# A change to a kernel

A Trainium2 kernel in raw Bass. Each change is traced through the code before it is run; then its result is given, and at the end why.

## The inputs

From the reference program:

~~~python
D_MODEL = 2048
BATCH = 1
SEQ = 256
DEPTH = 1
S5_GROUP_CH = 16
S5_STATE = 64
S5_WIDTH = D_MODEL
S5_GROUPS = S5_WIDTH // S5_GROUP_CH
DT_MIN = 1e-3
DT_MAX = 1e-1
DN_QK_HEADS = 16
DN_V_HEADS = 32
DN_HEAD_DIM = 128
DN_KEY_WIDTH = DN_QK_HEADS * DN_HEAD_DIM
DN_VALUE_WIDTH = DN_V_HEADS * DN_HEAD_DIM
DN_CONV_CH = 2 * DN_KEY_WIDTH + DN_VALUE_WIDTH
DN_CONV = 4
DN_CHUNK = 64
N_EXPERTS = 32
TOP_K = 4
D_EXPERT = 512
SWIGLU_LIMIT = 7.0
SWIGLU_ALPHA = 1.702
MOE_BLOCK = 128
DEEPNORM_ALPHA = (2 * DEPTH) ** 0.25
DEEPNORM_BETA = (8 * DEPTH) ** -0.25
LN_EPS = 1e-5
RMS_EPS = 1e-6
L2_EPS = 1e-6
S5_MAX_REAL = -1e-4
OFF_S5 = 0
OFF_QKV = OFF_S5 + S5_WIDTH
OFF_Z = OFF_QKV + DN_CONV_CH
OFF_BETA = OFF_Z + DN_VALUE_WIDTH
OFF_DECAY = OFF_BETA + DN_V_HEADS
OFF_GATE_S5 = OFF_DECAY + DN_V_HEADS
OFF_GATE_DN = OFF_GATE_S5 + D_MODEL
IN_COLS = OFF_GATE_DN + D_MODEL
kernel_name = 'hybrid_s5_gdn_moe_deepnorm'
~~~

The reference program's inputs, by name, type and shape:

~~~text
x: float32 [1, 256, 2048]
w_in: float32 [1, 2048, 18496]
dn_conv_w: float32 [1, 8192, 4]
dn_a_log: float32 [1, 32]
dn_dt_bias: float32 [1, 32]
dn_norm_w: float32 [1, 128]
w_dn_out: float32 [1, 4096, 2048]
s5_lam_re: float32 [1, 128, 64]
s5_lam_im: float32 [1, 128, 64]
s5_log_dt: float32 [1, 128]
s5_b_re: float32 [1, 128, 64, 16]
s5_b_im: float32 [1, 128, 64, 16]
s5_c_re: float32 [1, 128, 16, 64]
s5_c_im: float32 [1, 128, 16, 64]
s5_d: float32 [1, 128, 16]
w_glu_a: float32 [1, 2048, 2048]
w_glu_b: float32 [1, 2048, 2048]
w_mix_out: float32 [1, 2048, 2048]
ln1_g: float32 [1, 2048]
ln1_b: float32 [1, 2048]
w_router: float32 [1, 2048, 32]
b_router: float32 [1, 32]
w_gate: float32 [1, 32, 2048, 512]
b_gate: float32 [1, 32, 512]
w_up: float32 [1, 32, 2048, 512]
b_up: float32 [1, 32, 512]
w_down: float32 [1, 32, 512, 2048]
b_down: float32 [1, 32, 2048]
ln2_g: float32 [1, 2048]
ln2_b: float32 [1, 2048]
~~~

## The kernel

This version passes the check below. Parts that the changes do not touch are left out, as marked.

~~~python
import math
from contextlib import ExitStack
import concourse.bass as bass
from concourse import mybir
ALU = mybir.AluOpType
ACT = mybir.ActivationFunctionType
F32 = mybir.dt.float32
I32 = mybir.dt.int32
AX_X = mybir.AxisListType.X
P = 128
T = 256
MT = T // P
D = 2048
KD = D // P
SC = 256
RING = 3
H_V, H_QK = 32, 16
GROUPS = 8
GV, GQ = H_V // GROUPS, H_QK // GROUPS
LEVELS = 7
OFF_Q = 2048
OFF_K = OFF_Q + H_QK * P
OFF_V = OFF_K + H_QK * P
OFF_Z = OFF_V + H_V * P
OFF_BD = OFF_Z + H_V * P
OFF_GS5 = OFF_BD + 2 * H_V
OFF_GDN = OFF_GS5 + D
STEPS = 64
NCH = T // STEPS
NJ = 64
N_E, TOP_K, F_E = 32, 4, 512
KF = F_E // P
ALPHA = 2.0 ** 0.25
LIMIT, SW_ALPHA = 7.0, 1.702
LN_EPS, RMS_EPS, L2_EPS = 1e-5, 1e-6, 1e-6
TWO_PI = 2.0 * math.pi
TWO_PI_HI = 6.28125
TWO_PI_LO = TWO_PI - TWO_PI_HI
PI_SAFE = 3.1415925
S_GROUP = 0
S_U = S_GROUP + 6 * GROUPS
S_DN = S_U + 8
S_GLU = S_DN + 24
S_MIX = S_GLU + 24
U_USE = 2 * GROUPS
DN_USE = U_USE + 3
GLU_USE = DN_USE + 8
GS5_USE = U_USE + 2
MIX_USE = (GLU_USE + 8, GLU_USE + 8, GS5_USE + 8)
def build(nc, x, w_in, conv_w, a_log, dt_bias, norm_w, w_dn, lam_re, lam_im, log_dt, b_re, b_im, c_re, c_im,
          d_skip, w_glu_a, w_glu_b, w_mix, ln1_g, ln1_b, w_router, b_router, w_gate, b_gate, w_up, b_up,
          w_down, b_down, ln2_g, ln2_b, out):
    ds = bass.ds
    with ExitStack() as ctx:
        def sb(name, shape, dt=F32):
            return ctx.enter_context(nc.sbuf_tensor(name, shape, dt))
        def sem(name):
            return ctx.enter_context(nc.semaphore(name))
        ps = [ctx.enter_context(nc.psum_tensor(f"bank{i}", [P, 512], F32)) for i in range(8)]
        ident = sb("ident", [P, P])
        masks = sb("masks", [P, 8 * P])
        upper = masks[:, 0:P]
        ones = sb("ones", [P, P])
# ... lines 64 to 84 left out
        ARENA = 51000
        arena = sb("arena", [P, ARENA])
        def at(off, *dims):
            n = 1
            for d in dims:
                n *= d
            assert off + n <= ARENA, (off, dims)
            v = arena[:, off:off + n]
            if len(dims) == 1:
                return v
            names = "abcde"[:len(dims)]
            return v.rearrange(f"p ({' '.join(names)}) -> p {' '.join(names)}",
                               **{names[i]: dims[i] for i in range(1, len(dims))})
        ring = at(0, RING, KD, SC)
        XT = 12288
        xT = at(XT, KD, T)
        OT = 16384
        oT = at(OT, H_V, T)
        SH = 24576
# ... lines 104 to 116 left out
        R = at(SH + 7936, GV, P)
# ... lines 118 to 131 left out
        SS = at(SS0, STEPS + 1, 2, NJ)
        BT0 = SS0 + (STEPS + 1) * 2 * NJ
        BT = at(BT0, 2, KD, P)
        CT = at(BT0 + 4096, 2, KD, P)
        MG = BT0 + 8192
        mg = at(MG, KD, T)
        TM = MG + 4096
        Arr = at(TM, 2, NJ)
        Aim = at(TM + 128, 2, NJ)
        m1 = at(TM + 256, 2, NJ)
        m2 = at(TM + 384, 2, NJ)
# ... lines 143 to 154 left out
        h1 = at(SH, MT, D)
        acc = at(SH + 4096, MT, D)
        lnrow = at(XT, 2, D)
        h1T = at(XT, KD, T)
        GW = at(SH + 8192, KD, F_E)
        UW = at(SH + 16384, KD, F_E)
        DW = at(OT, KF, D)
# ... lines 162 to 166 left out
        brow = at(6144, 2, F_E)
        wr = at(7168, KD, N_E)
        ln2row = at(8192, 2, D)
        rt = at(TM, 8, MT, N_E)
        wt = rt[:, 0]
        rm = sb("rm", [P, 8, MT])
        wtT = at(TM + 512, T)[0:N_E]
        const_ready = sem("const_ready")
        load_free, scan_begun = sem("load_free"), sem("scan_begun")
        pro_loaded = sem("pro_loaded")
        slot_loaded = [sem(f"slot{i}_loaded") for i in range(RING)]
        bank_ready = [sem(f"bank{i}_ready") for i in range(3)]
        bank_taken = [sem(f"bank{i}_taken") for i in range(3)]
        xt_ready, xt_taken = sem("xt_ready"), sem("xt_taken")
        bd_ready, glog_ready, gcum_ready, prologue_done = (sem("bd_ready"), sem("glog_ready"), sem("gcum_ready"),
                                                           sem("prologue_done"))
        sp_in, sp_done, kd_in, kd_out = sem("sp_in"), sem("sp_done"), sem("kd_in"), sem("kd_out")
        s5_dve, s5_act, ln_act, rev_ready = sem("s5_dve"), sem("s5_act"), sem("ln_act"), sem("rev_ready")
# ... lines 185 to 198 left out
        s5_loaded, s5_tr, s5_trc, s5_step = sem("s5_loaded"), sem("s5_tr"), sem("s5_trc"), sem("s5_step")
        uch_ready = sem("uch_ready")
        bu_ready, bu_taken, chunk_filled, scan_done = (sem("bu_ready"), sem("bu_taken"), sem("chunk_filled"),
                                                       sem("scan_done"))
        y_ready, y_taken, gd_ready, merged_ready = sem("y_ready"), sem("y_taken"), sem("gd_ready"), sem("merged_ready")
        gelu_done = sem("gelu_done")
        glu_ready, glu_used = sem("glu_ready"), sem("glu_used")
        x_loaded, ln_loaded, ln_step = sem("x_loaded"), sem("ln_loaded"), sem("ln_step")
        h1_ready, ht_ready, ht_taken, logit_ready, wt_ready, wtt_ready, wtt_taken = (
            sem("h1_ready"), sem("ht_ready"), sem("ht_taken"), sem("logit_ready"), sem("wt_ready"),
            sem("wtt_ready"), sem("wtt_taken"))
        rt_loaded, rexp_in, rexp_out = sem("rt_loaded"), sem("rexp_in"), sem("rexp_out")
        bd2_ready, acc0_ready = sem("bd2_ready"), sem("acc0_ready")
        gw_loaded, uw_loaded, dw_loaded, brow_loaded = (sem("gw_loaded"), sem("uw_loaded"), sem("dw_loaded"),
                                                        sem("brow_loaded"))
        gate_done, gate_taken, up_done, up_taken = sem("gate_done"), sem("gate_taken"), sem("up_done"), sem("up_taken")
        sig_ready, hb_ready = sem("sig_ready"), sem("hb_ready")
        htr_ready, htr_taken = sem("htr_ready"), sem("htr_taken")
        dn_ready = [sem(f"down_bank{i}_ready") for i in range(2)]
        dn_taken = [sem(f"down_bank{i}_taken") for i in range(2)]
        ln2_loaded, out_ready, out_done = sem("ln2_loaded"), sem("out_ready"), sem("out_done")
        def in_rows(w):
            return w.rearrange("(p k) n -> p k n", k=KD)
        def tile_rows(w):
            return w.rearrange("(k p) n -> p k n", p=P)
        block = ctx.enter_context(nc.Block())
        @block.sync
        def _(sp):
# ... lines 227 to 231 left out
            sp.dma_start(normw, norm_w.rearrange("(p o) -> p o", o=1)).then_inc(pro_loaded, 16)
            def load_slot(buf, src, bank, taken):
                sp.wait_ge(bank_taken[bank], taken)
                sp.sem_inc(load_free, 1)
                sp.dma_start(ring[:, buf], src).then_inc(slot_loaded[buf], 16)
# ... lines 237 to 248 left out
            for c, cc in enumerate((c_re, c_im)):
                sp.dma_start(craw[:, c], cc.rearrange("(k a) q n -> (a q) k n", k=KD)).then_inc(s5_loaded, 16)
            sp.dma_start(dsk, d_skip.rearrange("(k a) q -> (a q) k", k=KD), allow_slow_non_contiguous=True).then_inc(s5_loaded, 16)
            with sp.Fori(0, 2) as q:
                for r in range(3):
# ... lines 254 to 266 left out
            sp.wait_ge(phase_done[2], 4)
            sp.dma_start(h1, x[0].rearrange("(m p) d -> p m d", p=P)).then_inc(x_loaded, 16)
            sp.dma_start(lnrow[:, 0], ln1_g.partition_broadcast(P)).then_inc(ln_loaded, 16)
            sp.dma_start(lnrow[:, 1], ln1_b.partition_broadcast(P)).then_inc(ln_loaded, 16)
            for r in range(1, 2):
                load_slot((S_MIX + r) % RING, tile_rows(w_mix[:, SC * r:SC * r + SC]), r, MIX_USE[r] + 1)
            with sp.Fori(0, 2) as q:
                for r in range(2, 5):
                    load_slot((S_MIX + r) % RING, tile_rows(w_mix[:, ds(768 * q + SC * r, SC)]), r % 3,
                              MIX_USE[r % 3] + r // 3 + 1 + q)
            def load_gate(e):
                sp.dma_start(GW.rearrange("p k n -> p (k n)"),
                             w_gate[ds(e, 1)].rearrange("o (p k) n -> p (o k n)", k=KD)).then_inc(gw_loaded, 16)
            def load_up(e):
                sp.dma_start(brow[:, 0], b_gate[ds(e, 1)].rearrange("o n -> (o n)").partition_broadcast(P)).then_inc(brow_loaded, 16)
                sp.dma_start(brow[:, 1], b_up[ds(e, 1)].rearrange("o n -> (o n)").partition_broadcast(P)).then_inc(brow_loaded, 16)
                sp.dma_start(UW.rearrange("p k n -> p (k n)"),
                             w_up[ds(e, 1)].rearrange("o (p k) n -> p (o k n)", k=KD)).then_inc(uw_loaded, 16)
            def load_down(e):
                sp.dma_start(DW.rearrange("p k n -> p (k n)"),
                             w_down[ds(e, 1)].rearrange("o (p k) n -> p (o k n)", k=KF)).then_inc(dw_loaded, 16)
            load_gate(0)
            sp.wait_ge(phase_done[3], 4)
            sp.dma_start(wr, w_router.rearrange("(p k) e -> p k e", k=KD)).then_inc(rt_loaded, 16)
            sp.dma_start(rt[:, 7, 0], b_router.partition_broadcast(P)).then_inc(rt_loaded, 16)
            sp.dma_start(rt[:, 7, 1], b_router.partition_broadcast(P)).then_inc(rt_loaded, 16)
            sp.dma_start(bdn[0:N_E, :], b_down).then_inc(rt_loaded, 16)
            load_up(0)
            sp.dma_start(ln2row[:, 0], ln2_g.partition_broadcast(P)).then_inc(ln2_loaded, 16)
            sp.dma_start(ln2row[:, 1], ln2_b.partition_broadcast(P)).then_inc(ln2_loaded, 16)
            with sp.Fori(0, N_E - 1) as e:
                sp.wait_ge(gate_done, e + 1)
                sp.sem_inc(load_free, 1)
                load_gate(e + 1)
                sp.wait_ge(dn_taken[1], 4 * e + 1)
                sp.sem_inc(load_free, 1)
                load_down(e)
                sp.wait_ge(up_taken, 2 * e + 2)
                sp.sem_inc(load_free, 1)
                load_up(e + 1)
            sp.wait_ge(dn_taken[1], 4 * N_E - 3)
            load_down(N_E - 1)
            for m in range(MT):
                sp.wait_ge(out_ready, m + 1)
                sp.dma_start(out[0, m * P:m * P + P, :], h1[:, m]).then_inc(out_done, 16)
            sp.wait_ge(out_done, 32)
        @block.gpsimd
        def _(pool):
# ... lines 315 to 349 left out
            pool.drain()
            g.tensor_scalar(halfmask[:, 0:1], halfmask[:, 1:2], -1.0, 1.0, ALU.mult, ALU.add).then_inc(const_ready, 1)
            with pool.Fori(0, GROUPS) as gi:
                for c in range(2):
# ... lines 354 to 374 left out
                g.tensor_tensor(qd.rearrange("p (b r) d -> p b r d", r=2),
                                qkT[:, 0, :, P:T].unsqueeze(2).to_broadcast([P, GQ, 2, P]),
                                Eg.rearrange("p (b r) d -> p b r d", r=2), ALU.mult)
                pool.drain()
                pool.sem_inc(aux_ready, 1)
            pool.sem_inc(phase_done[0], 1)
            pool.wait_ge(s5_step, 4)
            g.memset(SS[:, 0], 0.0)
            pool.drain()
            with pool.Fori(0, NCH) as ch:
                pool.wait_ge(chunk_filled, ch + 1)
                pool.sem_inc(scan_begun, 1)
                with pool.Fori(0, STEPS) as t:
                    prev = SS[:, ds(t, 1)].rearrange("p o c j -> p (o c) j")
                    cur = SS[:, ds(t + 1, 1)].rearrange("p o c j -> p (o c) j")
                    g.tensor_tensor(m1, Arr, prev, ALU.mult)
                    g.tensor_tensor(m2[:, 0], Aim[:, 0], SS[:, ds(t, 1), 1].rearrange("p o j -> p (o j)"), ALU.mult)
                    g.tensor_tensor(m2[:, 1], Aim[:, 1], SS[:, ds(t, 1), 0].rearrange("p o j -> p (o j)"), ALU.mult)
                    pool.drain()
                    g.tensor_tensor(m1, m1, m2, ALU.add)
                    pool.drain()
                    g.tensor_tensor(cur, cur, m1, ALU.add)
                    pool.drain()
                g.tensor_copy(SS[:, 0], SS[:, STEPS])
                pool.drain()
                pool.sem_inc(scan_done, 1)
            for i in (1, 2, 3):
                pool.sem_inc(phase_done[i], 1)
            pool.wait_ge(phase_done[2], 4)
            g.iota(rt[:, 4], pattern=[[0, MT], [-1, N_E]], base=N_E, channel_multiplier=0,
                   allow_small_or_imprecise_dtypes=True).then_inc(rev_ready, 1)
        @block.tensor
        def _(pe):
            mm, tr = nc.tensor.matmul, nc.tensor.transpose
            pe.wait_ge(pro_loaded, 96)
            pe.wait_ge(const_ready, 1)
            for i in range(8):
# ... lines 412 to 423 left out
            mm(ps[0][:, 0:64], upper, gl2, start=True, stop=True)
            mm(ps[0][:, 64:96], ones[:, :], glog[:, 0], start=True, stop=True).then_inc(gcum_ready, 1)
            pe.wait_ge(prologue_done, 1)
            def project(arrived, buf, bank, use, rhs):
                pe.wait_ge(slot_loaded[buf], arrived)
                pe.wait_ge(bank_taken[bank], use + 1)
                for ct in range(2):
                    for k in range(KD):
                        last = mm(ps[bank][:, ct * T:ct * T + T], ring[:, buf, k, ct * P:ct * P + P], rhs[:, k, :],
                                  start=k == 0, stop=k == KD - 1)
                last.then_inc(bank_ready[bank], 1)
            with pe.Fori(0, GROUPS) as g:
                for r in range(4):
# ... lines 437 to 452 left out
                for c in range(2):
                    pe.wait_ge(gu_ready, 2 * g + c + 1)
                    mm(ps[3 + 2 * c][:, :], ones[:, :], gU[:, c].rearrange("p a t -> p (a t)"),
                       start=True, stop=True).then_inc(gb_ready, 1)
                    for i in range(2):
                        for b in range(GQ):
# ... lines 459 to 510 left out
            def u_slot(s_div, r, use):
                project(16 * (s_div + 1), (S_U + r) % RING, r % 3, use, xT)
# ... lines 513 to 535 left out
            with pe.Fori(0, NCH) as ch:
# ... lines 537 to 547 left out
                for h in range(2):
                    project(16 * ((S_DN // RING + 1) + 2 * ch + h), S_DN % RING, 0, DN_USE + 2 * ch + h, xT)
                    pe.wait_ge(bank_taken[1], DN_USE + 2 * ch + h + 1)
                    for half in range(2):
                        buf = (S_DN + 1 + half) % RING
                        pe.wait_ge(slot_loaded[buf], 16 * ((S_DN + 1 + half) // RING + 1 + 2 * ch + h))
                        for ct in range(2):
                            for k in range(KD):
# ... lines 556 to 558 left out
                    last.then_inc(bank_ready[1], 1)
                pe.wait_ge(scan_done, ch + 1)
                pe.wait_ge(y_taken, ch + 1)
                for k in range(KD):
                    for i in range(4):
# ... lines 564 to 576 left out
            def mix_slot(s16, r, use):
                buf, bank = (S_MIX + r) % RING, 3 + r % 3
                pe.wait_ge(slot_loaded[buf], s16)
                pe.wait_ge(bank_taken[r % 3], use)
                for m in range(MT):
                    for k in range(KD):
                        last = mm(ps[bank][:, m * SC:m * SC + SC], mg[:, k, m * P:m * P + P], ring[:, buf, k, :],
                                  start=k == 0, stop=k == KD - 1)
                last.then_inc(bank_ready[r % 3], 1)
# ... lines 586 to 609 left out
            for m in range(MT):
                for n in range(4):
                    last = mm(ps[(2 + 4 * m + n) % 8][:, :], wtT[:, m * P:m * P + P], bdn[0:N_E, n * 512:n * 512 + 512],
                              start=True, stop=True)
            last.then_inc(bd2_ready, 1)
            pe.wait_ge(acc0_ready, 1)
            def gate(e):
                pe.wait_ge(gw_loaded, 16 * e + 16)
                pe.wait_ge(gate_taken, e + 1)
                for m in range(MT):
                    for k in range(KD):
                        last = mm(ps[m][:, :], h1T[:, k, m * P:m * P + P], GW[:, k, :], start=k == 0, stop=k == KD - 1)
                last.then_inc(gate_done, 1)
            def up(e):
                pe.wait_ge(uw_loaded, 16 * e + 16)
                for m in range(MT):
                    for k in range(KD):
                        last = mm(ps[2 + m][:, :], h1T[:, k, m * P:m * P + P], UW[:, k, :],
                                  start=k == 0, stop=k == KD - 1)
                last.then_inc(up_done, 1)
            def down(e):
                pe.wait_ge(hb_ready, e + 1)
                for m in range(MT):
                    for k in range(KF):
                        last = tr(ps[4 + m][:, k * P:k * P + P], hb[:, m, k::KF], ident[:, :])
                last.then_inc(htr_ready, 1)
                pe.wait_ge(htr_taken, e + 1)
                pe.wait_ge(dw_loaded, 16 * e + 16)
                for n in range(8):
                    pe.wait_ge(dn_taken[n % 2], 4 * e + n // 2 + 1)
                    for k in range(KF):
                        last = mm(ps[6 + n % 2][:, :], hT[:, k, (n // 4) * P:(n // 4) * P + P],
                                  DW[:, k, (n % 4) * 512:(n % 4) * 512 + 512], start=k == 0, stop=k == KF - 1)
                    last.then_inc(dn_ready[n % 2], 1)
            gate(0)
            up(0)
            with pe.Fori(1, N_E) as e:
                gate(e)
                down(e - 1)
                up(e)
            down(N_E - 1)
        @block.scalar
        def _(act):
            A = nc.scalar.activation
            for i in range(0, 8, 2):
                act.wait_ge(xt_ready, i + 1)
                nc.scalar.copy(xT[:, 2 * i:2 * i + 2, :], ps[i][:, :].rearrange("p (k t) -> p k t", k=2)).then_inc(xt_taken, 1)
            act.wait_ge(bd_ready, 1)
            bd = ps[0][:, 0:128].rearrange("p (m c) -> p m c", m=2)
# ... lines 659 to 671 left out
            with act.Fori(0, GROUPS) as g:
# ... lines 673 to 684 left out
                A(rn[:, 0:512], rn[:, 0:512], ACT.Exp, scale=-0.5, bias=lnq)
                A(rn[:, 512:1024], rn[:, 512:1024], ACT.Exp, scale=-0.5).then_inc(rn_ready, 1)
                act.wait_ge(tok_ready, g + 1)
                for c in range(2):
# ... lines 689 to 699 left out
                act.wait_ge(apply_pe, 6 * g + 2)
                nc.scalar.copy(Sst, ps[4][:, :].rearrange("p (a d) -> p a d", a=GV)).then_inc(apply_act, 1)
                act.wait_ge(apply_pe, 6 * g + 3)
                nc.scalar.copy(oT[:, ds(GV * g, GV), 0:P], ps[7][:, :].rearrange("p (a t) -> p a t", a=GV)).then_inc(apply_act, 1)
                act.wait_ge(apply_pe, 6 * g + 6)
                nc.scalar.copy(oT[:, ds(GV * g, GV), P:T], ps[6][:, :].rearrange("p (a t) -> p a t", a=GV)).then_inc(apply_act, 1)
                act.drain()
                A(sq.rearrange("p (a t) -> p a t", a=GV), oT[:, ds(GV * g, GV), :], ACT.Square).then_inc(osq_ready, 1)
# ... lines 708 to 710 left out
                act.drain()
                A(rn, rn, ACT.Exp, scale=-0.5).then_inc(orn_ready, 1)
            act.sem_inc(phase_done[0], 1)
            act.wait_ge(phase_done[0], 4)
            def take_u(bank, use, k):
                act.wait_ge(bank_ready[bank], use + 1)
                nc.scalar.copy(uT[:, k, :], ps[bank][:, :].rearrange("p (k t) -> p k t", k=2)).then_inc(bank_taken[bank], 1)
# ... lines 718 to 732 left out
            for n in range(0, 16):
# ... lines 734 to 736 left out
                if n >= 12:
                    A(dst, src, ACT.Copy, scale=-1.0).then_inc(s5_trc, 1)
                else:
                    nc.scalar.copy(dst, src).then_inc(s5_trc, 1)
            act.sem_inc(bu_taken, 1)
            view = SS[:, 1:STEPS + 1].rearrange("p t c (h k i) -> p h c i k t", h=2, i=4)
            with act.Fori(0, NCH) as ch:
                for c in range(2):
                    for kh in range(2):
                        act.wait_ge(bu_ready, 4 * ch + 2 * c + kh + 1)
                        for i in range(4):
                            nc.scalar.copy(view[:, kh, c, i], ps[4 + i][:, :].rearrange("p (k t) -> p k t", k=8))
# ... lines 749 to 751 left out
                for h in range(2):
                    act.wait_ge(bank_ready[0], DN_USE + 1 + 2 * ch + h)
                    act.wait_ge(merged_ready, 2 * ch + h + 1)
                    A(gdt, ps[0][:, :], ACT.Sigmoid)
                    act.drain()
                    act.sem_inc(bank_taken[0], 1)
                    act.sem_inc(gd_ready, 1)
            act.sem_inc(phase_done[1], 1)
            act.wait_ge(y_taken, NCH + 1)
            for i in range(4):
                last = A(uT[:, 4 * i:4 * i + 4], uT[:, 4 * i:4 * i + 4], ACT.Gelu_apprx_tanh)
            act.drain()
            act.sem_inc(gelu_done, 1)
            with act.Fori(0, 8) as c:
                act.wait_ge(glu_used, c + 1)
                act.wait_ge(bank_ready[1], GLU_USE + c + 1)
                A(ta, ps[1][:, :], ACT.Sigmoid).then_inc(bank_taken[1], 1)
                act.wait_ge(bank_ready[2], GS5_USE + 1 + c)
                A(tb, ps[2][:, :], ACT.Sigmoid).then_inc(bank_taken[2], 1)
                act.drain()
                act.sem_inc(glu_ready, 1)
# ... lines 773 to 782 left out
            for i in range(0, 8, 2):
                act.wait_ge(ht_ready, i + 1)
                nc.scalar.copy(h1T[:, 2 * i:2 * i + 2, :], ps[i][:, :].rearrange("p (k t) -> p k t", k=2)).then_inc(ht_taken, 1)
            for r in range(TOP_K):
                act.wait_ge(rexp_in, r + 1)
                A(rm[:, 4 + r], rm[:, 4 + r], ACT.Exp).then_inc(rexp_out, 1)
            def hidden(e):
                act.wait_ge(gate_taken, e + 2)
                A(sg, gb, ACT.Sigmoid, scale=SW_ALPHA).then_inc(sig_ready, 1)
            def turn(e):
                act.wait_ge(htr_ready, e + 1)
                for m in range(MT):
                    last = nc.scalar.copy(hT[:, :, m * P:m * P + P], ps[4 + m][:, :].rearrange("p (k t) -> p k t", k=KF))
                last.then_inc(htr_taken, 1)
            hidden(0)
            with act.Fori(1, N_E) as e:
                hidden(e)
                turn(e - 1)
            turn(N_E - 1)
            for m in range(MT):
                act.wait_ge(ln_step, MT + m + 1)
                v = stats[:, 50:51]
                A(v, v, ACT.Ln, bias=eps_ln)
                act.drain()
                A(v, v, ACT.Exp, scale=-0.5)
# ... lines 808 to 810 left out
        def _(dve):
            V = nc.vector
# ... lines 813 to 897 left out
                def by_head(v, width):
                    return v.unsqueeze(2).to_broadcast([P, GV, width])
# ... lines 900 to 993 left out
            for c in range(2):
                for g2 in range(2):
                    V.tensor_scalar(cwide[:, c, :, g2, :], craw[:, c], halfmask[:, g2:g2 + 1], None, ALU.mult)
            dve.drain()
            dve.sem_inc(s5_step, 1)
            dve.wait_ge(s5_trc, 16)
            dve.sem_inc(s5_step, 1)
            dve.sem_inc(y_taken, 1)
            dve.sem_inc(merged_ready, 1)
            with dve.Fori(0, NCH) as ch:
                V.tensor_copy(uch, uT[:, :, ds(STEPS * ch, STEPS)]).then_inc(uch_ready, 1)
                for h in range(2):
                    dve.wait_ge(bank_ready[1], DN_USE + 1 + 2 * ch + h)
                    dve.wait_ge(gd_ready, 2 * ch + h + 1)
                    V.tensor_tensor(mg[:, ds(4 * ch + 2 * h, 2), :], ps[1][:, :].rearrange("p (k t) -> p k t", k=2),
                                    gdt.rearrange("p (k t) -> p k t", k=2), ALU.mult)
                    dve.drain()
                    dve.sem_inc(bank_taken[1], 1)
                    dve.sem_inc(merged_ready, 1)
                dve.wait_ge(y_ready, ch + 1)
                for kh in range(2):
                    uv = uT[:, kh * 8:kh * 8 + 8, ds(STEPS * ch, STEPS)]
# ... lines 1016 to 1037 left out
            def take_mix(r, use, cols):
                dve.wait_ge(bank_ready[r % 3], use)
                hv = h1[:, :, cols]
                V.scalar_tensor_tensor(out=hv, in0=hv, scalar=ALPHA, in1=ps[3 + r % 3][:, :].rearrange("p (m n) -> p m n", m=2),
                                       op0=ALU.mult, op1=ALU.add)
                dve.drain()
                dve.sem_inc(bank_taken[r % 3], 1)
# ... lines 1045 to 1069 left out
                dve.wait_ge(ht_ready, i + 1)
                V.tensor_copy(h1T[:, 2 * i:2 * i + 2, :], ps[i][:, :].rearrange("p (k t) -> p k t", k=2)).then_inc(ht_taken, 1)
            lg, eq, oh, rev = rt[:, 1], rt[:, 2], rt[:, 3], rt[:, 4]
            dve.wait_ge(rt_loaded, 64)
            dve.wait_ge(logit_ready, 1)
            V.tensor_tensor(lg, ps[0][:, 0:MT * N_E].rearrange("p (m e) -> p m e", m=MT), rt[:, 7], ALU.add)
            V.memset(wt, 0.0)
            dve.wait_ge(rev_ready, 1)
            dve.drain()
            def wide(v):
                return v.unsqueeze(2).to_broadcast([P, MT, N_E])
            for r in range(TOP_K):
                V.tensor_reduce(rm[:, r], lg, AX_X, ALU.max)
                dve.drain()
# ... lines 1084 to 1088 left out
                dve.drain()
                V.tensor_reduce(rt[:, 5, :, 0:1].rearrange("p m o -> p (m o)"), eq, AX_X, ALU.max)
                dve.drain()
                V.tensor_tensor(oh, eq, rt[:, 5, :, 0:1].to_broadcast([P, MT, N_E]), ALU.is_equal)
                dve.drain()
                V.scalar_tensor_tensor(out=lg, in0=oh, scalar=-3.0e38, in1=lg, op0=ALU.mult, op1=ALU.add)
                dve.wait_ge(rexp_out, r + 1)
                V.tensor_tensor(oh, oh, wide(rm[:, 4 + r]), ALU.mult)
                dve.drain()
                V.tensor_tensor(wt, wt, oh, ALU.add)
                dve.drain()
            V.tensor_reduce(rm[:, 0], wt, AX_X, ALU.add)
            dve.drain()
            V.reciprocal(rm[:, 1], rm[:, 0])
# ... lines 1103 to 1106 left out
            dve.wait_ge(wtt_ready, 1)
            V.tensor_copy(wtT[:, :], ps[1][0:N_E, 0:T]).then_inc(wtt_taken, 1)
            dve.wait_ge(bd2_ready, 1)
            for m in range(MT):
                for n in range(4):
                    V.tensor_copy(acc[:, m, n * 512:n * 512 + 512], ps[(2 + 4 * m + n) % 8][:, :])
            dve.drain()
            dve.sem_inc(acc0_ready, 1)
            dve.sem_inc(gate_taken, 1)
            for b in range(2):
                dve.sem_inc(dn_taken[b], 1)
            def take_gate(e):
                dve.wait_ge(gate_done, e + 1)
                dve.wait_ge(brow_loaded, 32 * e + 32)
                for m in range(MT):
                    V.tensor_tensor(gb[:, m], ps[m][:, :], brow[:, 0], ALU.add)
                dve.drain()
                V.tensor_scalar(gb, gb, LIMIT, None, ALU.min)
                dve.drain()
                dve.sem_inc(gate_taken, 1)
            def take_up(e):
                dve.wait_ge(up_done, e + 1)
                for m in range(MT):
                    V.tensor_tensor(hb[:, m], ps[2 + m][:, :], brow[:, 1], ALU.add)
                dve.drain()
                dve.sem_inc(up_taken, 2)
                V.tensor_scalar(hb, hb, LIMIT, -LIMIT, ALU.min, ALU.max)
                dve.drain()
                V.scalar_tensor_tensor(out=hb, in0=hb, scalar=1.0, in1=gb, op0=ALU.add, op1=ALU.mult)
                dve.drain()
                dve.wait_ge(sig_ready, e + 1)
                for m in range(MT):
                    wcol = wt[:, m, ds(e, 1)] if not isinstance(e, int) else wt[:, m, e:e + 1]
                    V.scalar_tensor_tensor(out=hb[:, m], in0=hb[:, m], scalar=wcol, in1=sg[:, m],
                                           op0=ALU.mult, op1=ALU.mult)
                dve.drain()
                dve.sem_inc(hb_ready, 1)
            def add_down(e):
                for n in range(8):
                    av = acc[:, n // 4, (n % 4) * 512:(n % 4) * 512 + 512]
                    dve.wait_ge(dn_ready[n % 2], 4 * e + n // 2 + 1)
                    V.tensor_tensor(av, av, ps[6 + n % 2][:, :], ALU.add).then_inc(dn_taken[n % 2], 1)
            take_gate(0)
            take_up(0)
            with dve.Fori(1, N_E) as e:
                take_gate(e)
                add_down(e - 1)
                take_up(e)
            add_down(N_E - 1)
            dve.wait_ge(ln2_loaded, 32)
            dve.drain()
            for m in range(MT):
                V.scalar_tensor_tensor(out=h1[:, m], in0=h1[:, m], scalar=ALPHA, in1=acc[:, m], op0=ALU.mult, op1=ALU.add)
                dve.drain()
                norm(m, ln2row, MT + m)
                dve.sem_inc(out_ready, 1)
_INS = ['x', 'w_in', 'dn_conv_w', 'dn_a_log', 'dn_dt_bias', 'dn_norm_w', 'w_dn_out', 's5_lam_re', 's5_lam_im',
# ... lines 1164 to 1166 left out
def kernel(**inputs):
# ... lines 1168 to 1173 left out
    for name in _INS:
        a = _np.ascontiguousarray(inputs[name])
        arrays[f"in_{name}_dram"] = a
        ap = nc.dram_tensor(f"in_{name}_dram", a.shape, _mybir.dt.from_np(a.dtype), kind="ExternalInput").ap()
        args.append(ap if name == 'x' else ap[0])
    o = nc.dram_tensor("out_0_dram", (1, T, D), F32, kind="ExternalOutput").ap()
# ... lines 1180 to 1183 left out
~~~

## The check

Each version is built for the chip and then run in the instruction-level simulator with its race detector on. The run must end, and the outputs must be finite and agree with the reference within bounds. A version can fail by a data race, a semaphore race, a deadlock, NaN or inf, wrong values, a read of memory that it has not written, or a refusal by the build. The simulator fills memory that was never written with NaN and refuses most reads of bytes that still belong to an earlier tile. The race detector takes semaphore waits and drains, with what follows from them, as order. Queue order serves between TensorE's matmuls and transposes, except in the row-tile case below; on another engine it does not order a compute instruction's write after an earlier compute instruction's read, whatever the distance. It also counts as data races, when nothing orders them, two engines on one PSUM bank and 32-partition quadrant, reads included; two matmuls from different row tiles of one tiling mode into one bank and quadrant; and two Pool instructions in which different Q7 cores both read or both write the same 16 partitions, the cores being counted from each operand's start partition. A wait on an engine's compute instruction covers its earlier compute instructions. Most reads of SBUF or PSUM bytes last written under another tensor's name are refused, padding included.

## Change 1, to the kernel above

~~~diff
--- before.py
+++ after.py
@@ -31,6 +31,7 @@
 N_E, TOP_K, F_E = 32, 4, 512
 KF = F_E // P
 ALPHA = 2.0 ** 0.25
+CAP = 64
 LIMIT, SW_ALPHA = 7.0, 1.702
 LN_EPS, RMS_EPS, L2_EPS = 1e-5, 1e-6, 1e-6
 TWO_PI = 2.0 * math.pi
@@ -171,6 +172,17 @@
         wt = rt[:, 0]
         rm = sb("rm", [P, 8, MT])
         wtT = at(TM + 512, T)[0:N_E]
+        xg = at(2048, KD, CAP)
+        sgb = at(3072, F_E)
+        ssg = at(3584, F_E)
+        shb = at(4096, F_E)
+        shT = at(4608, KF, CAP)
+        pwT = at(4864, T)
+        ysb = at(0, D)
+        Psel = at(TM + 768, MT, CAP)
+        Pw = at(TM + 768 + MT * CAP, MT, CAP)
+        slots1 = at(TM + 768 + 2 * MT * CAP, CAP)
+        flag = sb("flag", [P, 1], I32)
         const_ready = sem("const_ready")
         load_free, scan_begun = sem("load_free"), sem("scan_begun")
         pro_loaded = sem("pro_loaded")
@@ -203,6 +215,11 @@
         y_ready, y_taken, gd_ready, merged_ready = sem("y_ready"), sem("y_taken"), sem("gd_ready"), sem("merged_ready")
         gelu_done = sem("gelu_done")
         glu_ready, glu_used = sem("glu_ready"), sem("glu_used")
+        sel_ready, pos_ready, flag_ready, upper_ready = (sem("sel_ready"), sem("pos_ready"), sem("flag_ready"),
+                                                         sem("upper_ready"))
+        p_built, xg_done, xg_taken, y_copied, sc_done, sc_taken, sdn_done = (
+            sem("p_built"), sem("xg_done"), sem("xg_taken"), sem("y_copied"), sem("sc_done"), sem("sc_taken"),
+            sem("sdn_done"))
         x_loaded, ln_loaded, ln_step = sem("x_loaded"), sem("ln_loaded"), sem("ln_step")
         h1_ready, ht_ready, ht_taken, logit_ready, wt_ready, wtt_ready, wtt_taken = (
             sem("h1_ready"), sem("ht_ready"), sem("ht_taken"), sem("logit_ready"), sem("wt_ready"),
@@ -294,18 +311,34 @@
             load_up(0)
             sp.dma_start(ln2row[:, 0], ln2_g.partition_broadcast(P)).then_inc(ln2_loaded, 16)
             sp.dma_start(ln2row[:, 1], ln2_b.partition_broadcast(P)).then_inc(ln2_loaded, 16)
-            with sp.Fori(0, N_E - 1) as e:
-                sp.wait_ge(gate_done, e + 1)
-                sp.sem_inc(load_free, 1)
-                load_gate(e + 1)
-                sp.wait_ge(dn_taken[1], 4 * e + 1)
-                sp.sem_inc(load_free, 1)
-                load_down(e)
-                sp.wait_ge(up_taken, 2 * e + 2)
-                sp.sem_inc(load_free, 1)
-                load_up(e + 1)
-            sp.wait_ge(dn_taken[1], 4 * N_E - 3)
-            load_down(N_E - 1)
+            sp.wait_ge(flag_ready, 1)
+            over = sp.value_load(flag[0:1, 0:1], min_val=0, max_val=1)
+            with sp.If(over < 1):
+                with sp.Fori(0, N_E - 1) as e:
+                    sp.wait_ge(gate_done, e + 1)
+                    sp.sem_inc(load_free, 1)
+                    load_gate(e + 1)
+                    sp.wait_ge(y_copied, 4 * e + 2)
+                    sp.sem_inc(load_free, 1)
+                    load_down(e)
+                    sp.wait_ge(up_taken, 2 * e + 2)
+                    sp.sem_inc(load_free, 1)
+                    load_up(e + 1)
+                sp.wait_ge(y_copied, 4 * N_E - 2)
+                load_down(N_E - 1)
+            with sp.If(over > 0):
+                with sp.Fori(0, N_E - 1) as e:
+                    sp.wait_ge(gate_done, e + 1)
+                    sp.sem_inc(load_free, 1)
+                    load_gate(e + 1)
+                    sp.wait_ge(dn_taken[1], 4 * e + 1)
+                    sp.sem_inc(load_free, 1)
+                    load_down(e)
+                    sp.wait_ge(up_taken, 2 * e + 2)
+                    sp.sem_inc(load_free, 1)
+                    load_up(e + 1)
+                sp.wait_ge(dn_taken[1], 4 * N_E - 3)
+                load_down(N_E - 1)
             for m in range(MT):
                 sp.wait_ge(out_ready, m + 1)
                 sp.dma_start(out[0, m * P:m * P + P, :], h1[:, m]).then_inc(out_done, 16)
@@ -378,31 +411,18 @@
                 pool.drain()
                 pool.sem_inc(aux_ready, 1)
             pool.sem_inc(phase_done[0], 1)
-            pool.wait_ge(s5_step, 4)
-            g.memset(SS[:, 0], 0.0)
-            pool.drain()
-            with pool.Fori(0, NCH) as ch:
-                pool.wait_ge(chunk_filled, ch + 1)
-                pool.sem_inc(scan_begun, 1)
-                with pool.Fori(0, STEPS) as t:
-                    prev = SS[:, ds(t, 1)].rearrange("p o c j -> p (o c) j")
-                    cur = SS[:, ds(t + 1, 1)].rearrange("p o c j -> p (o c) j")
-                    g.tensor_tensor(m1, Arr, prev, ALU.mult)
-                    g.tensor_tensor(m2[:, 0], Aim[:, 0], SS[:, ds(t, 1), 1].rearrange("p o j -> p (o j)"), ALU.mult)
-                    g.tensor_tensor(m2[:, 1], Aim[:, 1], SS[:, ds(t, 1), 0].rearrange("p o j -> p (o j)"), ALU.mult)
-                    pool.drain()
-                    g.tensor_tensor(m1, m1, m2, ALU.add)
-                    pool.drain()
-                    g.tensor_tensor(cur, cur, m1, ALU.add)
-                    pool.drain()
-                g.tensor_copy(SS[:, 0], SS[:, STEPS])
-                pool.drain()
-                pool.sem_inc(scan_done, 1)
             for i in (1, 2, 3):
                 pool.sem_inc(phase_done[i], 1)
             pool.wait_ge(phase_done[2], 4)
             g.iota(rt[:, 4], pattern=[[0, MT], [-1, N_E]], base=N_E, channel_multiplier=0,
-                   allow_small_or_imprecise_dtypes=True).then_inc(rev_ready, 1)
+                   allow_small_or_imprecise_dtypes=True)
+            g.iota(slots1, pattern=[[1, CAP]], base=1, channel_multiplier=0, allow_small_or_imprecise_dtypes=True)
+            g.memset(upper, 1.0)
+            pool.drain()
+            g.affine_select(out=upper, in_=upper, compare_op=ALU.is_ge, fill=0.0, base=0,
+                            pattern=[[1, P]], channel_multiplier=-1)
+            pool.drain()
+            pool.sem_inc(rev_ready, 1)
         @block.tensor
         def _(pe):
             mm, tr = nc.tensor.matmul, nc.tensor.transpose
@@ -613,6 +633,12 @@
                               start=True, stop=True)
             last.then_inc(bd2_ready, 1)
             pe.wait_ge(acc0_ready, 1)
+            sel = rt[:, 6]
+            mm(ps[2][:, 0:N_E], upper, sel[:, 0], start=True, stop=True)
+            mm(ps[2][:, N_E:2 * N_E], ones[:, :], sel[:, 0], start=True, stop=False)
+            mm(ps[2][:, N_E:2 * N_E], upper, sel[:, 1], start=False, stop=True)
+            mm(ps[2][:, 2 * N_E:3 * N_E], ones[:, :], sel[:, 0], start=True, stop=False)
+            mm(ps[2][:, 2 * N_E:3 * N_E], ones[:, :], sel[:, 1], start=False, stop=True).then_inc(pos_ready, 1)
             def gate(e):
                 pe.wait_ge(gw_loaded, 16 * e + 16)
                 pe.wait_ge(gate_taken, e + 1)
@@ -641,13 +667,75 @@
                         last = mm(ps[6 + n % 2][:, :], hT[:, k, (n // 4) * P:(n // 4) * P + P],
                                   DW[:, k, (n % 4) * 512:(n % 4) * 512 + 512], start=k == 0, stop=k == KF - 1)
                     last.then_inc(dn_ready[n % 2], 1)
-            gate(0)
-            up(0)
-            with pe.Fori(1, N_E) as e:
-                gate(e)
-                down(e - 1)
-                up(e)
-            down(N_E - 1)
+            def gather(e):
+                pe.wait_ge(p_built, e + 1)
+                if not isinstance(e, int):
+                    pe.wait_ge(sc_taken, 8 * e - 6)
+                for i in range(2):
+                    for k in range(8):
+                        for m in range(MT):
+                            last = mm(ps[i][:, k * CAP:k * CAP + CAP], h1[:, m, 8 * i + k::KD], Psel[:, m],
+                                      start=m == 0, stop=m == MT - 1)
+                    last.then_inc(xg_done, 1)
+            def expand(bank, w, loaded, e, done):
+                pe.wait_ge(loaded, 16 * e + 16)
+                for k in range(KD):
+                    last = mm(ps[bank][0:CAP, :], xg[:, k, :], w[:, k, :], start=k == 0, stop=k == KD - 1)
+                last.then_inc(done, 1)
+            def sgate(e):
+                pe.wait_ge(xg_taken, 2 * e + 2)
+                pe.wait_ge(gate_taken, e + 1)
+                expand(2, GW, gw_loaded, e, gate_done)
+            def sturn(e):
+                pe.wait_ge(hb_ready, e + 1)
+                for m in range(MT):
+                    tr(ps[4][0:CAP, 256 + m * P:256 + m * P + P], Pw[:, m], ident[:, :])
+                for k in range(KF):
+                    last = tr(ps[4][:, k * CAP:k * CAP + CAP], shb[0:CAP, k::KF], ident[0:CAP, 0:CAP])
+                last.then_inc(htr_ready, 1)
+            def sdown(e):
+                pe.wait_ge(htr_taken, e + 1)
+                pe.wait_ge(dw_loaded, 16 * e + 16)
+                pe.wait_ge(sc_taken, 8 * e + 4)
+                for n in range(4):
+                    pe.wait_ge(y_copied, 4 * e + n + 1)
+                    for k in range(KF):
+                        last = mm(ps[5 + n % 2][0:CAP, :], shT[:, k, :], DW[:, k, n * 512:n * 512 + 512],
+                                  start=k == 0, stop=k == KF - 1)
+                    last.then_inc(sdn_done, 1)
+            def scatter(e):
+                pe.wait_ge(y_copied, 4 * e + 6)
+                for n in range(8):
+                    pe.wait_ge(sc_taken, 8 * e + n + 1)
+                    last = mm(ps[(0, 1, 6, 7)[n % 4]][:, :], pwT[0:CAP, (n // 4) * P:(n // 4) * P + P],
+                              ysb[0:CAP, (n % 4) * 512:(n % 4) * 512 + 512], start=True, stop=True)
+                    last.then_inc(sc_done, 1)
+            def sparse(e):
+                gather(e)
+                sturn(e - 1)
+                sgate(e)
+                sdown(e - 1)
+                expand(3, UW, uw_loaded, e, up_done)
+                scatter(e - 1)
+            pe.wait_ge(flag_ready, 1)
+            over = pe.value_load(flag[0:1, 0:1], min_val=0, max_val=1)
+            with pe.If(over < 1):
+                gather(0)
+                sgate(0)
+                expand(3, UW, uw_loaded, 0, up_done)
+                with pe.Fori(1, N_E) as e:
+                    sparse(e)
+                sturn(N_E - 1)
+                sdown(N_E - 1)
+                scatter(N_E - 1)
+            with pe.If(over > 0):
+                gate(0)
+                up(0)
+                with pe.Fori(1, N_E) as e:
+                    gate(e)
+                    down(e - 1)
+                    up(e)
+                down(N_E - 1)
         @block.scalar
         def _(act):
             A = nc.scalar.activation
@@ -794,11 +882,40 @@
                 for m in range(MT):
                     last = nc.scalar.copy(hT[:, :, m * P:m * P + P], ps[4 + m][:, :].rearrange("p (k t) -> p k t", k=KF))
                 last.then_inc(htr_taken, 1)
-            hidden(0)
-            with act.Fori(1, N_E) as e:
-                hidden(e)
-                turn(e - 1)
-            turn(N_E - 1)
+            def sgather(e):
+                for i in range(2):
+                    act.wait_ge(xg_done, 2 * e + i + 1)
+                    nc.scalar.copy(xg[:, 8 * i:8 * i + 8, :], ps[i][:, :].rearrange("p (k t) -> p k t", k=8)).then_inc(xg_taken, 1)
+            def shidden(e):
+                act.wait_ge(gate_taken, e + 2)
+                A(ssg[0:CAP], sgb[0:CAP], ACT.Sigmoid, scale=SW_ALPHA).then_inc(sig_ready, 1)
+            def sturn(e):
+                act.wait_ge(htr_ready, e + 1)
+                nc.scalar.copy(shT, ps[4][:, 0:KF * CAP].rearrange("p (k t) -> p k t", k=KF))
+                nc.scalar.copy(pwT[0:CAP], ps[4][0:CAP, 256:512]).then_inc(htr_taken, 1)
+            def sdown(e):
+                for n in range(4):
+                    act.wait_ge(sdn_done, 4 * e + n + 1)
+                    nc.scalar.copy(ysb[0:CAP, n * 512:n * 512 + 512], ps[5 + n % 2][0:CAP, :]).then_inc(y_copied, 1)
+            act.wait_ge(flag_ready, 1)
+            over = act.value_load(flag[0:1, 0:1], min_val=0, max_val=1)
+            with act.If(over < 1):
+                act.sem_inc(y_copied, 2)
+                sgather(0)
+                shidden(0)
+                with act.Fori(1, N_E) as e:
+                    sgather(e)
+                    sturn(e - 1)
+                    shidden(e)
+                    sdown(e - 1)
+                sturn(N_E - 1)
+                sdown(N_E - 1)
+            with act.If(over > 0):
+                hidden(0)
+                with act.Fori(1, N_E) as e:
+                    hidden(e)
+                    turn(e - 1)
+                turn(N_E - 1)
             for m in range(MT):
                 act.wait_ge(ln_step, MT + m + 1)
                 v = stats[:, 50:51]
@@ -997,12 +1114,29 @@
             dve.drain()
             dve.sem_inc(s5_step, 1)
             dve.wait_ge(s5_trc, 16)
-            dve.sem_inc(s5_step, 1)
+            V.memset(SS[:, 0], 0.0)
+            dve.drain()
             dve.sem_inc(y_taken, 1)
             dve.sem_inc(merged_ready, 1)
             with dve.Fori(0, NCH) as ch:
                 V.tensor_copy(uch, uT[:, :, ds(STEPS * ch, STEPS)]).then_inc(uch_ready, 1)
+                dve.wait_ge(chunk_filled, ch + 1)
+                dve.sem_inc(scan_begun, 1)
                 for h in range(2):
+                    with dve.Fori(h * STEPS // 2, (h + 1) * STEPS // 2) as t:
+                        prev = SS[:, ds(t, 1)].rearrange("p o c j -> p (o c) j")
+                        cur = SS[:, ds(t + 1, 1)].rearrange("p o c j -> p (o c) j")
+                        V.tensor_tensor(m1, Arr, prev, ALU.mult)
+                        V.tensor_tensor(m2[:, 0], Aim[:, 0], SS[:, ds(t, 1), 1].rearrange("p o j -> p (o j)"), ALU.mult)
+                        V.tensor_tensor(m2[:, 1], Aim[:, 1], SS[:, ds(t, 1), 0].rearrange("p o j -> p (o j)"), ALU.mult)
+                        V.tensor_tensor(cur, cur, m1, ALU.add)
+                        dve.drain()
+                        V.tensor_tensor(cur, cur, m2, ALU.add)
+                        dve.drain()
+                    if h == 1:
+                        V.tensor_copy(SS[:, 0], SS[:, STEPS])
+                        dve.drain()
+                        dve.sem_inc(scan_done, 1)
                     dve.wait_ge(bank_ready[1], DN_USE + 1 + 2 * ch + h)
                     dve.wait_ge(gd_ready, 2 * ch + h + 1)
                     V.tensor_tensor(mg[:, ds(4 * ch + 2 * h, 2), :], ps[1][:, :].rearrange("p (k t) -> p k t", k=2),
@@ -1073,7 +1207,9 @@
             dve.wait_ge(rt_loaded, 64)
             dve.wait_ge(logit_ready, 1)
             V.tensor_tensor(lg, ps[0][:, 0:MT * N_E].rearrange("p (m e) -> p m e", m=MT), rt[:, 7], ALU.add)
+            sel = rt[:, 6]
             V.memset(wt, 0.0)
+            V.memset(sel, 0.0)
             dve.wait_ge(rev_ready, 1)
             dve.drain()
             def wide(v):
@@ -1092,7 +1228,9 @@
                 V.tensor_tensor(oh, eq, rt[:, 5, :, 0:1].to_broadcast([P, MT, N_E]), ALU.is_equal)
                 dve.drain()
                 V.scalar_tensor_tensor(out=lg, in0=oh, scalar=-3.0e38, in1=lg, op0=ALU.mult, op1=ALU.add)
+                V.tensor_tensor(sel, sel, oh, ALU.add)
                 dve.wait_ge(rexp_out, r + 1)
+                dve.drain()
                 V.tensor_tensor(oh, oh, wide(rm[:, 4 + r]), ALU.mult)
                 dve.drain()
                 V.tensor_tensor(wt, wt, oh, ALU.add)
@@ -1112,6 +1250,14 @@
                     V.tensor_copy(acc[:, m, n * 512:n * 512 + 512], ps[(2 + 4 * m + n) % 8][:, :])
             dve.drain()
             dve.sem_inc(acc0_ready, 1)
+            pos = rt[:, 5]
+            dve.wait_ge(pos_ready, 1)
+            V.tensor_copy(pos, ps[2][:, 0:MT * N_E].rearrange("p (m e) -> p m e", m=MT))
+            V.tensor_reduce(rm[:, 0, 0:1], ps[2][:, 2 * N_E:3 * N_E], AX_X, ALU.max)
+            dve.drain()
+            V.tensor_scalar(flag[:, :], rm[:, 0, 0:1], CAP + 0.5, None, ALU.is_gt)
+            dve.drain()
+            dve.sem_inc(flag_ready, 1)
             dve.sem_inc(gate_taken, 1)
             for b in range(2):
                 dve.sem_inc(dn_taken[b], 1)
@@ -1146,13 +1292,66 @@
                     av = acc[:, n // 4, (n % 4) * 512:(n % 4) * 512 + 512]
                     dve.wait_ge(dn_ready[n % 2], 4 * e + n // 2 + 1)
                     V.tensor_tensor(av, av, ps[6 + n % 2][:, :], ALU.add).then_inc(dn_taken[n % 2], 1)
-            take_gate(0)
-            take_up(0)
-            with dve.Fori(1, N_E) as e:
-                take_gate(e)
-                add_down(e - 1)
-                take_up(e)
-            add_down(N_E - 1)
+            def column(v, m, e):
+                return v[:, m, e:e + 1] if isinstance(e, int) else v[:, m, ds(e, 1)]
+            def select(e):
+                for m in range(MT):
+                    V.tensor_scalar(Psel[:, m], slots1, column(pos, m, e), column(sel, m, e), ALU.is_equal, ALU.mult)
+                dve.drain()
+                dve.sem_inc(p_built, 1)
+            def stake_gate(e):
+                dve.wait_ge(gate_done, e + 1)
+                dve.wait_ge(brow_loaded, 32 * e + 32)
+                V.tensor_tensor(sgb[0:CAP], ps[2][0:CAP, :], brow[0:CAP, 0], ALU.add)
+                dve.drain()
+                V.tensor_scalar(sgb[0:CAP], sgb[0:CAP], LIMIT, None, ALU.min)
+                dve.drain()
+                dve.sem_inc(gate_taken, 1)
+            def stake_up(e):
+                dve.wait_ge(up_done, e + 1)
+                V.tensor_tensor(shb[0:CAP], ps[3][0:CAP, :], brow[0:CAP, 1], ALU.add)
+                for m in range(MT):
+                    V.tensor_scalar(Pw[:, m], slots1, column(pos, m, e), column(wt, m, e), ALU.is_equal, ALU.mult)
+                dve.drain()
+                dve.sem_inc(up_taken, 2)
+                V.tensor_scalar(shb[0:CAP], shb[0:CAP], LIMIT, -LIMIT, ALU.min, ALU.max)
+                dve.drain()
+                V.scalar_tensor_tensor(out=shb[0:CAP], in0=shb[0:CAP], scalar=1.0, in1=sgb[0:CAP],
+                                       op0=ALU.add, op1=ALU.mult)
+                dve.drain()
+                dve.wait_ge(sig_ready, e + 1)
+                V.tensor_tensor(shb[0:CAP], shb[0:CAP], ssg[0:CAP], ALU.mult)
+                dve.drain()
+                dve.sem_inc(hb_ready, 1)
+            def add_scatter(e):
+                for n in range(8):
+                    av = acc[:, n // 4, (n % 4) * 512:(n % 4) * 512 + 512]
+                    dve.wait_ge(sc_done, 8 * e + n + 1)
+                    V.tensor_tensor(av, av, ps[(0, 1, 6, 7)[n % 4]][:, :], ALU.add).then_inc(sc_taken, 1)
+            over = dve.value_load(flag[0:1, 0:1], min_val=0, max_val=1)
+            with dve.If(over < 1):
+                dve.sem_inc(sc_taken, 4)
+                select(0)
+                stake_gate(0)
+                select(1)
+                stake_up(0)
+                with dve.Fori(1, N_E - 1) as e:
+                    stake_gate(e)
+                    select(e + 1)
+                    stake_up(e)
+                    add_scatter(e - 1)
+                stake_gate(N_E - 1)
+                stake_up(N_E - 1)
+                add_scatter(N_E - 2)
+                add_scatter(N_E - 1)
+            with dve.If(over > 0):
+                take_gate(0)
+                take_up(0)
+                with dve.Fori(1, N_E) as e:
+                    take_gate(e)
+                    add_down(e - 1)
+                    take_up(e)
+                add_down(N_E - 1)
             dve.wait_ge(ln2_loaded, 32)
             dve.drain()
             for m in range(MT):
~~~

### Trace

1. The diff, hunk by hunk.
 - Adds `CAP = 64`, arena views `xg`, `sgb`, `ssg`, `shb`, `shT`, `pwT`, `ysb` at columns 0 to 5120, `Psel`, `Pw`, `slots1` at TM+768 to TM+1088, `flag` (int32), and new semaphores.
 - SP: expert loads sit under `If(over < 1)` or `If(over > 0)`; the sparse form frees DW by `y_copied`.
 - Pool: the S5 scan is removed; `slots1` and a rebuilt `upper` are written before `rev_ready`.
 - PE: position matmuls in bank 2, then the sparse expert path on banks 0 to 7.
 - ACT: sparse copies and sigmoid.
 - DVE: takes the scan, builds `sel`, `pos` and `flag`, and runs the sparse path.

2. Scan order. Does anything wait on what left Pool? The removed waits are `s5_step` 4 and `chunk_filled`. DVE now runs `wait_ge(s5_trc, 16)`, memset of `SS[:, 0]`, drain, then per chunk `wait_ge(chunk_filled, ch + 1)`. Trip 0: `uch_ready` reaches 1, PE makes the Bu banks, ACT fills SS 1..64, DVE scans t = 0..31 and takes h = 0. ACT's h = 1 needs `merged_ready` 2, which DVE gives after h = 0. DVE then scans 32..63 and increments `scan_done` before waiting on `bank_ready[1]`. PE's two projections stand before its `scan_done` wait. No cycle in trip 0, and trips 1 to 3 repeat it. Other waiters on `s5_step` or `scan_begun` would be in omitted lines.

3. Scan hazards. The I4 instruction `V.tensor_tensor(cur, cur, m1, ALU.add)` reads `m1` with no drain since I1 wrote it. Is that a race? Two whole DVE instructions, the `m2` halves, lie between. The Trainium skill's VectorE page measures the stale read between consecutive ops and says one intervening DVE op removes it. The check's rule denies queue order to a write after a read, while this is a read after a write. `m2` is read only after a drain. The next trip's writes of `m1` and `m2` follow drains, as does the second write of `cur`. `SS[:, 0]` is copied after a drain. This remains the least certain access.

4. SS against other engines. ACT refills SS for ch+1 after `bu_ready`, whose PE instruction follows PE's `scan_done` wait and the y matmuls. The copy into `SS[:, 0]` drains before `scan_done`. Closed.

5. `upper` and positions. `affine_select` keeps j - p >= 0, so the matmul sums tokens p <= output token: an inclusive count from 1, matching `slots1` with base 1. Pool drains before `rev_ready`, DVE waits for it, and PE follows through `acc0_ready`. The three column groups in bank 2 run one after another; each `start=True` clears the bank's bits after the preceding group ended. Token tile 1 adds the full total of tile 0. DVE reads `pos` and the maximum after `pos_ready`, and drains before `flag_ready`. `flag` is 0 or 1 on all partitions.

6. `sel`. The memset is drained, `oh` is added before being scaled, and a drain now stands before the write of `oh`. Omitted lines 1084 to 1088 and 1103 to 1106 could touch `rt[:, 6]`; the printed ones do not.

7. Gather. Do the columns match the weights? `h1[:, m, 8*i+k::KD]` gives d = 16p + 8i + k, the `(p k)` order of `GW`. Output is [128, 64], eight per bank, 512 columns. For e = 1 the wait is `sc_taken` 2, with a seed of 4. For e = 16 it is 122: scatter 14's n = 5 gives 4 + 112 + 6 = 122, its last use of bank 1. For e = 31 it is 242, likewise from scatter 29. ACT's reads of banks 0 and 1 close through `xg_taken` in `sgate`.

8. Bank 6 serves both `sdown` and `scatter`. `sdown(e)` waits for `sc_taken` 8e+4, all earlier adds. Inside it, `y_copied` 4e+n+1 with seed 2 means copy n-2 is complete. `scatter(e)` waits 4e+6, all four copies. Its `sc_taken` 8e+n+1 frees the use four back, the same bank. Exact on first, middle and last trips.

9. Operand reuse.
 - `Psel`: `select(e+1)` follows `gate_done` e+1, behind gather e.
 - `Pw` and `shb`: `stake_up(e)` follows `up_done` e+1, issued after `sturn(e-1)`.
 - `pwT` and `shT`: ACT waits for `htr_ready`, a PE instruction behind scatter and sdown of the previous expert.
 - `ysb`: `sdown(e)` starts after the adds of e-1.
 - `sgb`: `sig_ready` covers ACT's read. `ssg`: ACT's next write waits for the next `gate_taken`, behind DVE's drain.
 - `xg`: ACT's wait for gather e covers up(e-1).
 - Bank 3: the next up waits for `uw_loaded`, which follows `up_taken`.
 - Bank 4: `sdown(e)` waits for `htr_taken` before the next turn.

10. Transposes. `Pw[:, m]` [128, 64] goes to [64, 128], and `shb[0:CAP, k::KF]` [64, 128] with a 64-wide identity goes to [128, 64]. They use columns 256..511 and 0..255 of bank 4. K = 64 starts at partition 0, so no second row tile is involved. Row order 4p + k matches `DW`. Empty slots have zero columns in `pwT` and finite y.

11. Deadlock at the edges. PE e = 1: gather(1) needs `p_built` 2, from `select(1)` after `stake_gate(0)`; up(0) is already issued. `sturn(0)` needs `hb_ready` 1, from `stake_up(0)`, whose sigmoid precedes ACT's loop. DVE's loop ends at 30 with `select(31)`; then gate 31, up 31, adds 30 and 31. PE's `sdown(30)` needs `sc_taken` 244, reached in DVE trip 30 by add 29. SP's last wait is 126 = 2 + 4*31. Everything is met.

12. Last two adds. `add_scatter(30)` and `add_scatter(31)` write the same `acc` without a drain. Scatter 31, n waits for `sc_taken` 249+n, beyond the 245+n of the earlier add, so `sc_done` orders them. Closed.

13. Space. The ring views end at 5120, below `brow` at 6144. `bdn`'s place is unprinted; sparse writes follow its reads through `bd2_ready`. The arena is one tensor, so names agree.

14. Overflow takes the dense branch, with its counters intact. Forecast: a pass. The riskiest access is `m1` in I4, closed by the two intervening instructions; the sparse pipeline's seeds and counts all agree.

Verdict before the run: it passes the check (chance of passing: 72 in 100).

### Result

The version failed with a data race.

~~~text
RaceCondition: Single-core race (core 0)
READ(arena) without proper synchronization with prior op WRITE(arena) which is DVE instruction #860, but this READ is only synchronized with DVE instructions through #859.
Prior Instruction I-3736 : DVE TensorTensor out=[dt.float32@arena_set+49536:[[51000, 128], [1, 128]]] in=[dt.float32@arena_set+49280:[[51000, 128], [1, 128]], dt.float32@arena_set:R[DVE_tmp_3743][[51000, 128], [1, 128]]] op=AluOpType.mult 
Current Instruction I-3753 : DVE TensorTensor out=[dt.float32@arena_set:R[DVE_tmp_3762][[51000, 128], [1, 128]]] in=[dt.float32@arena_set:R[DVE_tmp_3762][[51000, 128], [1, 128]], dt.float32@arena_set+49536:[[51000, 128], [1, 128]]] op=AluOpType.add 
~~~

## Trying a fix

The prior write I-3736 is DVE's mult into 49536. Its first input at 49280 is `Arr` at TM, so 49536 is TM+256, `m1`. The read I-3753 is `V.tensor_tensor(cur, cur, m1, ALU.add)`. Step 3 weighed this pair and wrongly closed it with the two `m2` multiplies between. The check takes only waits and drains as order, so the read reaches #859 and misses #860. The change set this off by moving the first add ahead of the trip's first drain, where the Pool form drained before reading `m1`. A repair must supply DVE completion after the `m1` write. A drain just before the add does so, covers both `m2` halves, and keeps the scan on DVE. No other printed added DVE read lacks such order.

~~~diff
--- before.py
+++ after.py
@@ -1130,4 +1130,5 @@
                         V.tensor_tensor(m2[:, 0], Aim[:, 0], SS[:, ds(t, 1), 1].rearrange("p o j -> p (o j)"), ALU.mult)
                         V.tensor_tensor(m2[:, 1], Aim[:, 1], SS[:, ds(t, 1), 0].rearrange("p o j -> p (o j)"), ALU.mult)
+                        dve.drain()
                         V.tensor_tensor(cur, cur, m1, ALU.add)
                         dve.drain()
~~~

The drain completes all three multiplies before either add. The drain after the first add still orders the second write of `cur`, and the last one orders the next trip's reads and rewrites. No semaphore count or address changes, so the patch adds no deadlock. The risk is a fault hidden behind the first: omitted uses of `rt[:, 6]`, of the old scan semaphores or of the space taken by the sparse tiles. The printed seeds and counts agree, so a pass is favoured. Chance of passing: 77 in 100.

The patched version passed the check.

The run confirms that one drain in each scan trip clears the report and exposes no second fault; the patched version was not run on a chip. The patch cures the fault and keeps the scan on VectorE. "The check takes only waits and drains as order" is too wide: queue order also serves between TensorE's matmuls and transposes, except in the row-tile case that the check's text gives.

## Why change 1 failed

The deciding rule is in the check's text: waits and drains, with what follows from them, make order, and between compute instructions queue order serves only for TensorE's matmuls and transposes, except in the row-tile case. Before the change, the Pool loop's `pool.drain()` after the `m2` multiplies stood before `g.tensor_tensor(m1, m1, m2, ALU.add)`.

The Trainium skill's VectorE page measures stale same-engine reads between consecutive ops, and says one intervening DVE op removes them. Here there are two, so by those measurements the read would not be stale; they were made on other access patterns, though, and the page also says AWS's compiler wants a semaphore for such a read. The failing order on a chip was not run.

The trace in hindsight. Step 3 found the exact pair and closed it wrongly. It cited the skill's remark on one intervening op, and argued that the check denies queue order only to a write after a read. That assumed a chip measurement counts as order for the race detector.

The check's own text lists what it takes as order, semaphore waits and drains, and reserves queue order for TensorE. The sentence on a write after an earlier read adds a case; it does not excuse a read after a write. The removed Pool lines showed a drain at this very point and the added lines showed none.

Step 14 rightly named this access the riskiest, but repeated the mistake by calling it closed by "the two intervening instructions". Step 10 has a slip that does not bear on the result: an empty slot is a zero row of `pwT`, not a zero column. The recounted numbers of steps 7, 8, 11 and 12 (122, 242, 244, 126, 249+n against 245+n) are right, and the patched version passed with those counts unchanged.

To carry over. When a change drops or moves a drain or a wait, check every pair of accesses to the same bytes that it ordered, where at least one is a write, against the race detector's own list of what orders; intervening instructions that remove a measured stale read on the chip are not on that list.
